# A change to a kernel

A Trainium2 kernel in Tile for eight cores. Each change is traced through the code before it is run; then its result is given, and at the end why.

## The inputs

From the reference program:

~~~python
D_MODEL = 2048
BATCH = 1
SEQ = 512
DEPTH = 1
CHUNK = 64
D_SSM = D_MODEL
SSM_HEAD_DIM = 64
SSM_HEADS = D_SSM // SSM_HEAD_DIM
SSM_GROUPS = 8
HEADS_PER_GROUP = SSM_HEADS // SSM_GROUPS
D_STATE = 128
SSM_CONV = 4
D_XBC = D_SSM + 2 * SSM_GROUPS * D_STATE
NORM_GROUPS = 8
D_CONV = D_MODEL
CONV_GROUPS = 32
CONFORMER_KERNEL = 31
D_MIX = D_SSM + D_CONV
SPLITS = [D_SSM, D_SSM + D_XBC, D_SSM + D_XBC + SSM_HEADS,
          D_SSM + D_XBC + SSM_HEADS + D_CONV, D_SSM + D_XBC + SSM_HEADS + 2 * D_CONV]
D_IN = D_SSM + D_XBC + SSM_HEADS + 3 * D_CONV
EPS = 1e-5
kernel_name = "hybrid_ssd_conformer_conv_trunk"
_first_inputs = setup_float32
_narrow_inputs = setup_float32
~~~

The reference program's inputs, by name, type and shape, before any split over the cores:

~~~text
x: bfloat16 [1, 512, 2048]
norm_w: bfloat16 [1, 2048]
w_in: bfloat16 [1, 2048, 12320]
ssm_conv_w: bfloat16 [1, 4, 4096]
ssm_conv_b: bfloat16 [1, 4096]
dt_bias: bfloat16 [1, 32]
a_log: bfloat16 [1, 32]
d_skip: bfloat16 [1, 32]
ssm_norm_w: bfloat16 [1, 2048]
conf_conv_w: bfloat16 [1, 31, 2048]
conf_conv_b: bfloat16 [1, 2048]
ln_w: bfloat16 [1, 2048]
ln_b: bfloat16 [1, 2048]
w_out: bfloat16 [1, 4096, 2048]
final_norm_w: bfloat16 [2048]
~~~

## The kernel

This version passes the check below.

~~~python
import concourse.bass as bass
from concourse import mybir
from concourse.libnrt import (
    PhysicalAddress,
    get_dma_mask_from_physical,
    logical_to_physical_core_id,
)
AX = ("core_a", "core_b", "hbm")
BF = mybir.dt.bfloat16
F32 = mybir.dt.float32
ACT = mybir.ActivationFunctionType
OP = mybir.AluOpType
EPS = 1e-5
def input_shard_spec():
    return {
        "dt_bias": (None, AX),
        "a_log": (None, AX),
        "d_skip": (None, AX),
        "ssm_norm_w": (None, AX),
        "conf_conv_w": (None, None, AX),
        "conf_conv_b": (None, AX),
        "ln_w": (None, AX),
        "ln_b": (None, AX),
        "w_out": (None, None, AX),
        "final_norm_w": (AX,),
    }
def kernel(tc, ins, outs):
    nc = tc.nc
    out = outs[0]
    pid = nc.sync.partition_id()
    pida = nc.scalar.partition_id()
    pidp = nc.gpsimd.partition_id()
    groups = [list(range(8))]
    x = ins["x"]
    w_in = ins["w_in"]
    import contextlib
    with contextlib.ExitStack() as st:
        const = st.enter_context(tc.sbuf_pool(name="const", bufs=1))
        work = st.enter_context(tc.sbuf_pool(name="work", bufs=2))
        psum = st.enter_context(tc.psum_pool(name="psum", bufs=1))
        dram = st.enter_context(tc.tile_pool(name="dram", bufs=1, space=bass.MemoryType.DRAM))
        man = contextlib.ExitStack()
        ET = mybir.EngineType
        man.enter_context(tc.manual_schedule(engines={ET.Activation, ET.PE, ET.DVE, ET.SP}))
        def acc(name):
            return psum.tile([128, 512], F32, name=name, tag="acc", bufs=4)
        def tpp(shape, dt, name):
            return psum.tile(shape, dt, name=name, tag="tp", bufs=2)
        def aux(shape, dt, name):
            return psum.tile(shape, dt, name=name, tag="aux", bufs=2)
        nwt = const.tile([16, 128], BF, name="nwt")
        nc.gpsimd.dma_start(out=nwt[:], in_=ins["norm_w"][0, :].rearrange("(a b) -> a b", b=128))
        ident = const.tile([128, 128], BF, name="ident")
        nc.gpsimd.memset(ident[:], 0.0)
        nc.gpsimd.affine_select(
            out=ident[:], in_=ident[:], compare_op=OP.not_equal, fill=1.0, base=0,
            pattern=[[-1, 128]], channel_multiplier=1,
        )
        xT = const.tile([128, 16, 512], BF, name="xT", tag="big")
        w_cv = const.tile([128, 16, 256], BF, name="w_cv", tag="w0")
        w_ca = const.tile([128, 16, 256], BF, name="w_ca", tag="w1")
        w_x = const.tile([128, 16, 256], BF, name="w_x", tag="w_x")
        w_B = const.tile([128, 16, 128], BF, name="w_B", tag="w_B")
        w_C = const.tile([128, 16, 128], BF, name="w_C", tag="w_C")
        w_z = const.tile([128, 16, 256], BF, name="w_z", tag="w_z")
        w_cg = const.tile([128, 16, 256], BF, name="w_cg", tag="w_cg")
        w_dt = const.tile([128, 16, 4], BF, name="w_dt")
        wo = const.tile([128, 32, 256], BF, name="wo", tag="big")
        xres = const.tile([128, 4, 256], BF, name="xres")
        bc4 = const.tile([128, 3, 4], BF, name="bc4")
        fw = const.tile([128, 256], BF, name="fw")
        prm = const.tile([92, 128], BF, name="prm")
        def wload(tile_, col, n, k0, k1, eng=nc.sync):
            src = w_in[0, k0 * 128 : k1 * 128, bass.ds(col, n)]
            eng.dma_start(
                out=tile_[:, k0:k1, :], in_=src.rearrange("(k p) n -> p k n", p=128)
            )
        scw, scb = ins["ssm_conv_w"], ins["ssm_conv_b"]
        nc.scalar.preload_act_table_set("natural_log_exp_and_others")
        for a in range(0, 16, 2):
            nc.sync.dma_start_transpose(out=xT[:, a : a + 2, :], in_=x[0, :, a * 128 : (a + 2) * 128])
            q, eng = (pida, nc.scalar) if a < 8 else (pid, nc.sync)
            wload(w_cv, q * 256 + 6176, 256, a, a + 2, eng)
            wload(w_ca, q * 256 + 8224, 256, a, a + 2, eng)
        wload(w_dt, pid * 4 + 6144, 4, 0, 16)
        wload(w_B, pid * 128 + 4096, 128, 0, 16)
        wload(w_C, pid * 128 + 5120, 128, 0, 16)
        wload(w_x, pid * 256 + 2048, 256, 0, 16)
        wload(w_z, pid * 256, 256, 0, 16)
        epst = const.tile([128, 1], F32, name="epst")
        warm = const.tile([128, 512], BF, name="warm", tag="Eall")
        nc.vector.memset(warm[:], 0.0)
        nc.vector.memset(epst[:], EPS)
        wps = aux([128, 512], F32, "wps")
        for i in range(5):
            nc.tensor.matmul(wps[:], warm[:, 0:128], warm[:], start=True, stop=True)
        D32 = const.tile([128, 32], BF, name="D32")
        with nc.allow_low_precision("0/1 masks"):
            nc.vector.tensor_reduce(
                D32[:], ident[:].rearrange("p (b m) -> p m b", b=4), mybir.AxisListType.X, OP.add
            )
        identf = const.tile([128, 128], F32, name="identf")
        nc.gpsimd.memset(prm[32:64, :], 0.0)
        cwi = ins["conf_conv_w"]
        for s_ in range(4):
            n = 8 - s_ // 3
            nc.gpsimd.dma_start(
                out=prm[0 : 8 * n, 32 * s_ : 32 * s_ + 32],
                in_=cwi[0, s_ : 4 * n - 3 + s_ : 4, :].rearrange("q (g c) -> q g c", g=8),
            )
        for r0, nm in ((0, "conf_conv_b"), (2, "ssm_norm_w"), (4, "ln_w"), (6, "ln_b")):
            nc.gpsimd.dma_start(
                out=prm[80 + r0 : 82 + r0, :], in_=ins[nm][0, :].rearrange("(a b) -> a b", b=128)
            )
        for q, nm in enumerate(("dt_bias", "a_log", "d_skip")):
            nc.gpsimd.dma_start(out=bc4[:, q, :], in_=ins[nm][0:1, :].broadcast_to([128, 4]))
        for lo, col_, n in (
            (0, pidp * 256, 256), (256, pidp * 128 + 2048, 128), (384, pidp * 128 + 3072, 128)
        ):
            nc.gpsimd.dma_start(
                out=prm[64 + lo // 32 : 64 + (lo + n) // 32, :].rearrange("g (s c) -> g s c", s=4),
                in_=scw[0, :, bass.ds(col_, n)].rearrange("s (g c) -> g s c", c=32),
            )
            nc.gpsimd.dma_start(
                out=prm[88 + lo // 128 : 88 + (lo + n) // 128, :],
                in_=scb[0, bass.ds(col_, n)].rearrange("(a b) -> a b", b=128),
            )
        nc.gpsimd.tensor_copy(identf[:], ident[:])
        onesf = const.tile([128, 128], F32, name="onesf")
        nc.gpsimd.memset(onesf[:], 1.0)
        onesb = const.tile([128, 32], BF, name="onesb")
        nc.gpsimd.memset(onesb[:], 1.0)
        triuf = const.tile([128, 128], F32, name="triuf")
        nc.gpsimd.memset(triuf[:], 1.0)
        nc.gpsimd.affine_select(
            out=triuf[:], in_=triuf[:], compare_op=OP.is_ge, fill=0.0, base=0,
            pattern=[[1, 128]], channel_multiplier=-1,
        )
        onesg = const.tile([128, 128], BF, name="onesg")
        nc.gpsimd.memset(onesg[:], 1.0 / 256.0)
        onesq = const.tile([128, 128], BF, name="onesq")
        nc.gpsimd.memset(onesq[:], 2.0**-11)
        ones8 = const.tile([128, 128], BF, name="ones8")
        nc.gpsimd.memset(ones8[:], 1.0 / 2048.0)
        triub = const.tile([128, 128], BF, name="triub")
        nc.gpsimd.tensor_copy(triub[:], triuf[:])
        glu = [const.tile([128, 544], BF, name=f"glu{c}") for c in range(2)]
        pre = [const.tile([128, 515], BF, name=f"pre{i}") for i in range(4)]
        for c in range(2):
            nc.gpsimd.memset(glu[c][:, 0:30], 0.0)
            nc.gpsimd.memset(glu[c][:, 542:544], 0.0)
        for i in range(4):
            nc.gpsimd.memset(pre[i][:, 0:3], 0.0)
        gld = dram.tile([256, 544], BF, name="gld")
        prd = [dram.tile([256, 515], BF, name=f"prd{i}") for i in range(2)]
        stall = const.tile([128, 2, 512], BF, name="stall")
        nc.gpsimd.memset(stall[:], 0.0)
        ev_s = const.tile([128, 2, 8, 512], BF, name="ev_s")
        wS = const.tile([128, 80], BF, name="wS")
        PT = const.tile([128, 12], F32, name="PT")
        def col(i):
            return PT[:, i : i + 1]
        nwp = tpp([128, 16], BF, "nwp")
        nc.tensor.transpose(nwp[:], nwt[:], ident[0:16, 0:16])
        nw = const.tile([128, 16], F32, name="nw")
        nc.vector.tensor_copy(nw[:], nwp[:])
        for i in range(1):
            nc.tensor.matmul(wps[:], warm[:, 0:128], warm[:], start=True, stop=True)
        uT = const.tile([128, 16, 512], BF, name="uT", tag="uT")
        g1 = [acc(f"g1_{i}") for i in range(4)]
        dtp = aux([128, 4, 4], F32, "dtp")
        sq = const.tile([128, 16, 512], BF, name="sq", tag="ev_c")
        def scale(kt):
            nc.vector.tensor_scalar(uT[:, kt, :], xT[:, kt, :], nw[:, kt : kt + 1], None, OP.mult)
        def square(kt):
            if kt % 2 or kt < 3:
                nc.vector.tensor_tensor(sq[:, kt, :], xT[:, kt, :], xT[:, kt, :], OP.mult)
            else:
                nc.scalar.activation(sq[:, kt, :], xT[:, kt, :], ACT.Square)
            if kt % 2:
                nc.vector.tensor_tensor(sq[:, kt - 1, :], sq[:, kt - 1, :], sq[:, kt, :], OP.add)
                if kt > 1:
                    nc.vector.tensor_tensor(sq[:, 0, :], sq[:, 0, :], sq[:, kt - 1, :], OP.add)
        rtok = const.tile([128, 4], F32, name="rtok")
        rbc = const.tile([128, 512], F32, name="rbc")
        def rms():
            msb = tpp([128, 512], F32, "msb")
            rtp = aux([128, 4], F32, "rtp")
            nc.tensor.matmul(msb[:], onesq[:], sq[:, 0, :], start=True, stop=True)
            for t in range(4):
                nc.tensor.matmul(
                    rtp[:, t : t + 1], sq[:, 0, t * 128 : (t + 1) * 128], onesq[:, 0:1], start=True, stop=True
                )
            nc.scalar.activation(rtok[:], rtp[:], ACT.Ln, bias=epst[:])
            nc.scalar.activation(rtok[:], rtok[:], ACT.Exp, scale=-0.5)
            nc.scalar.activation(rbc[:], msb[:], ACT.Ln, bias=epst[:])
            nc.scalar.activation(rbc[:], rbc[:], ACT.Exp, scale=-0.5)
        Sw = const.tile([128, 80, 32], BF, name="Sw")
        def filters():
            wsp = tpp([128, 92], F32, "wsp")
            nc.tensor.matmul(wsp[:], prm[:], ident[0:92, 0:92], start=True, stop=True)
            nc.vector.tensor_copy(PT[:], wsp[:, 80:92])
            nc.vector.tensor_scalar(wS[:, 0:64], wsp[:, 0:64], 0.5, None, OP.mult)
            nc.vector.tensor_copy(wS[:, 64:80], wsp[:, 64:80])
            for a, b in ((64, 80), (0, 32), (32, 64)):
                nc.gpsimd.tensor_tensor(
                    Sw[:, a:b, :], D32[:].unsqueeze(1).broadcast_to([128, b - a, 32]),
                    wS[:, a:b].unsqueeze(2).broadcast_to([128, b - a, 32]), OP.mult,
                )
        def dt_mm(kt):
            for t in range(4):
                nc.tensor.matmul(
                    dtp[:, t, :], uT[:, kt, t * 128 : (t + 1) * 128], w_dt[:, kt, :],
                    start=kt == 0 and t == 0, stop=kt == 15, skip_group_check=True,
                )
        def g1_order(kt):
            if kt < 2:
                return [(k, 2 * kt + i) for k in range(2) for i in range(2)]
            return [(kt, i) for i in range(4)]
        for kt in range(3):
            scale(kt)
        for kt in range(3):
            square(kt)
        for kt in range(16):
            if kt + 3 < 16:
                scale(kt + 3)
            if kt + 3 < 16:
                square(kt + 3)
            if kt == 14:
                rms()
            for k, i in g1_order(kt):
                nc.tensor.matmul(
                    g1[i][:], (w_cv, w_ca)[i // 2][:, k, (i % 2) * 128 : (i % 2 + 1) * 128], uT[:, k, :],
                    start=k == 0, stop=k == 15,
                )
            for k in {12: range(0, 5), 13: range(5, 10), 14: range(10, 16)}.get(kt, ()):
                dt_mm(k)
            if kt == 10:
                filters()
        def wo_load(q):
            nc.sync.dma_start(
                out=wo[:, 8 * q : 8 * q + 8, :],
                in_=ins["w_out"][0, q * 1024 : (q + 1) * 1024, :].rearrange("(k p) n -> p k n", p=128),
            )
        hdt = const.tile([128, 4, 4], F32, name="hdt")
        nc.vector.tensor_tensor(hdt[:], dtp[:], rtok[:].unsqueeze(2).broadcast_to([128, 4, 4]), OP.mult)
        nc.vector.tensor_tensor(hdt[:], hdt[:], bc4[:, 0:1, :].broadcast_to([128, 4, 4]), OP.add)
        ab = const.tile([128, 4, 4], F32, name="ab")
        nc.vector.scalar_tensor_tensor(ab[:], hdt[:], -1.0, hdt[:], OP.mult, OP.min)
        relu = const.tile([128, 4, 4], F32, name="relu")
        nc.vector.tensor_scalar(relu[:], hdt[:], 0.0, None, OP.max)
        ea = const.tile([128, 4], F32, name="ea")
        nc.scalar.activation(ea[:], bc4[:, 1, :], ACT.Exp)
        ex = const.tile([128, 4, 4], F32, name="ex")
        nc.scalar.activation(ex[:], ab[:], ACT.Exp)
        nc.scalar.activation(ex[:], ex[:], ACT.Ln, bias=1.0)
        G = const.tile([128, 8, 540], BF, name="G", tag="G")
        cvss, ths = [], []
        def evac_a(c):
            cas = work.tile([128, 512], BF, name="cas", tag="cas", bufs=2)
            nc.vector.tensor_tensor(cas[:], g1[2 + c][:], rbc[:], OP.mult)
            th = work.tile([128, 512], BF, name="th", tag="b", bufs=3)
            nc.scalar.activation(th[:], cas[:], ACT.Tanh, scale=0.5)
            ths.append(th)
        def evac_b(c):
            cvs = work.tile([128, 512], BF, name="cvs", tag="cvs", bufs=2)
            nc.vector.tensor_tensor(cvs[:], g1[c][:], rbc[:], OP.mult)
            cvss.append(cvs)
        nc.scalar.preload_act_table_set("silu_and_others")
        evac_a(0)
        dt = const.tile([128, 4, 4], F32, name="dt")
        nc.vector.tensor_tensor(dt[:], relu[:], ex[:], OP.add)
        adt = const.tile([128, 4, 4], F32, name="adt")
        nc.vector.scalar_tensor_tensor(
            adt[:], dt[:], -1.0, ea[:].unsqueeze(1).broadcast_to([128, 4, 4]), OP.mult, OP.mult
        )
        pad = const.tile([128, 4, 4], F32, name="pad")
        nc.vector.memset(pad[:, 0, :], 0.0)
        nc.vector.tensor_copy(pad[:, 1, :], adt[:, 0, :])
        nc.vector.tensor_tensor(pad[:, 2, :], adt[:, 0, :], adt[:, 1, :], OP.add)
        nc.vector.tensor_tensor(pad[:, 3, :], pad[:, 2, :], adt[:, 2, :], OP.add)
        evac_a(1)
        dsk = const.tile([128, 2], F32, name="dsk")
        nc.vector.tensor_copy(dsk[0:64, :], bc4[0:64, 2, 0:4:2])
        nc.vector.tensor_copy(dsk[64:128, :], bc4[64:128, 2, 1:4:2])
        dgD = const.tile([128, 2, 128], BF, name="dgD")
        for c in range(2):
            nc.gpsimd.tensor_scalar(dgD[:, c, :], ident[:], dsk[:, c : c + 1], None, OP.mult)
        def proj(w, lo, name, hooks={}, a=None):
            a = acc(name) if a is None else a
            for kt in range(16):
                if kt in hooks:
                    hooks[kt]()
                nc.tensor.matmul(
                    a[:], w[:, kt, lo : lo + 128], uT[:, kt, :], start=kt == 0, stop=kt == 15
                )
            return a
        G4 = [const.tile([128, 2, 4, 512], BF, name=f"G4_{i}", tag=f"w{i}") for i in range(2)]
        def pxbc(i, hooks={}):
            w, lo = ((w_B, 0), (w_C, 0), (w_x, 0), (w_x, 128))[i]
            a = proj(w, lo, f"pxbc{i}", hooks, tpp([128, 512], F32, "pB") if i == 0 else None)
            nc.vector.tensor_tensor(pre[i][:, 3:515], a[:], rbc[:], OP.mult)
            nc.sync.dma_start(out=prd[i // 2][(i % 2) * 128 : (i % 2 + 1) * 128, :], in_=pre[i][:])
            if i == 1:
                for s_ in range(4):
                    nc.sync.dma_start(
                        out=G4[0][32 * s_ : 32 * s_ + 32, :, :, :].rearrange("c i g t -> c (i g) t"),
                        in_=prd[0][:, s_ : s_ + 512].rearrange("(g c) t -> c g t", g=8),
                    )
            elif i == 2:
                Gload(0)
                Gload(1)
            elif i == 3:
                for i_ in range(2):
                    for s_ in range(4):
                        nc.sync.dma_start(
                            out=G4[1][32 * s_ : 32 * s_ + 32, i_],
                            in_=prd[1][i_ * 128 : (i_ + 1) * 128, s_ : s_ + 512].rearrange("(g c) t -> c g t", g=4),
                        )
                Gload(2)
                Gload(3)
        def Gload(s_):
            nc.sync.dma_start(
                out=G[32 * s_ : 32 * s_ + 32, :, :],
                in_=gld[:, s_ : s_ + 540].rearrange("(g c) t -> c g t", g=8),
            )
        xbc = [const.tile([128, 512], BF, name=f"xbc{i}") for i in range(4)]
        def conv4(i):
            k = (2, 3, 0, 1)[i]
            a = acc(f"c4_{i}")
            for g in range(4):
                nc.tensor.matmul(
                    a[32 * g : 32 * g + 32, :], Sw[:, 64 + 4 * k + g, :], G4[i // 2][:, i % 2, g, :],
                    start=True, stop=True, tile_position=(0, 32 * g),
                )
            nc.scalar.activation(xbc[i][:], a[:], ACT.Silu, bias=col(8 + k))
        aps = aux([128, 16], F32, "aps")
        acs = const.tile([128, 16], F32, name="acs")
        nacs = const.tile([128, 16], F32, name="nacs")
        aT = const.tile([16, 128], F32, name="aT")
        aTd = dram.tile([16, 128], F32, name="aTd")
        abc = const.tile([128, 16, 128], F32, name="abc", tag="ev_c")
        def cum():
            nc.tensor.matmul(aps[:], triuf[:], adt[:].rearrange("p i h -> p (i h)"), start=True, stop=False)
            nc.tensor.matmul(aps[:], onesf[:], pad[:].rearrange("p i h -> p (i h)"), start=False, stop=True)
            nc.vector.tensor_copy(acs[:], aps[:])
            nc.vector.tensor_scalar(nacs[:], acs[:], -1.0, None, OP.mult)
        def cumT():
            atp = aux([16, 128], F32, "atp")
            nc.tensor.transpose(atp[:], acs[:], identf[:])
            nc.vector.tensor_copy(aT[:], atp[:])
            nc.scalar.dma_start(out=aTd[:], in_=aT[:])
        def glu_mul(c):
            nc.vector.scalar_tensor_tensor(
                glu[c][:, 30:542], ths[c][:], 1.0, cvss[c][:], OP.add, OP.mult
            )
            nc.sync.dma_start(out=gld[c * 128 : (c + 1) * 128, :], in_=glu[c][:])
        def spread():
            nc.scalar.preload_act_table_set("natural_log_exp_and_others")
            nc.scalar.dma_start(
                out=abc[:].rearrange("p c l -> p (c l)"),
                in_=aTd[:].rearrange("c l -> (c l)").unsqueeze(0).broadcast_to([128, 2048]),
            )
        pxbc(
            0,
            {
                5: cum, 4: lambda: evac_b(0), 9: cumT, 8: lambda: glu_mul(0),
                10: lambda: (evac_b(1), glu_mul(1)), 11: spread,
            },
        )
        pxbc(1)
        Eall = const.tile([128, 5120], BF, name="Eall", tag="Eall")
        Ed = Eall[:, 0:2048].rearrange("p (h i l) -> p h i l", h=4, i=4)
        Eo, eo = [], 2048
        for i in range(3):
            n = (3 - i) * 512
            Eo.append(Eall[:, eo : eo + n].rearrange("p (h l) -> p h l", h=4))
            eo += n
        def decay(h):
            sd = work.tile([128, 4, 128], F32, name="sd", tag="f", bufs=4)
            for t in range(4):
                b_ = nacs[:, 4 * t + h : 4 * t + h + 1]
                nc.vector.tensor_scalar(sd[:, t, :], abc[:, 4 * t + h, :], b_, 0.0, OP.add, OP.min)
                if t < 3:
                    nc.scalar.activation(
                        Eo[t][:, h, :].rearrange("p (i l) -> p i l", l=128), abc[:, 4 * t + 4 + h :: 4, :],
                        ACT.Exp, bias=b_,
                    )
            nc.scalar.activation(Ed[:, h], sd[:], ACT.Exp)
        pxbc(2)
        for h in range(4):
            decay(h)
        nc.scalar.preload_act_table_set("silu_and_others")
        pxbc(3)
        wload(w_cg, pid * 256 + 10272, 256, 0, 16)
        for q in range(4):
            wo_load(q)
        nc.sync.dma_start(
            out=xres[:], in_=x[0, :, bass.ds(pid * 256, 256)].rearrange("(t p) n -> p t n", p=128)
        )
        nc.sync.dma_start(
            out=fw[:], in_=ins["final_norm_w"][:].unsqueeze(0).broadcast_to([128, 256])
        )
        cc = [const.tile([128, 512], BF, name=f"cc{c}") for c in range(2)]
        cq = [const.tile([128, 512], BF, name=f"cq{c}") for c in range(2)]
        yyt = const.tile([128, 2, 2, 512], BF, name="yyt", tag="w_B")
        yc, ys = yyt[:, 0], yyt[:, 1]
        stat = const.tile([64, 2, 512], BF, name="stat", tag="w_C")
        cst = contextlib.ExitStack()
        def conv31(c, a, hooks={}):
            for q in range(8):
                if q in hooks:
                    hooks[q]()
                for g in range(4):
                    nc.tensor.matmul(
                        a[32 * g : 32 * g + 32, :], Sw[:, 8 * q + 4 * c + g, :],
                        G[:, 4 * c + g, 4 * q : 4 * q + 512],
                        start=q == 0, stop=q == 7, tile_position=(0, 32 * g),
                    )
        def evac31(c):
            nc.vector.tensor_scalar(cc[c][:], a31[c][:], col(c), None, OP.add)
            nc.vector.tensor_tensor(cq[c][:], cc[c][:], cc[c][:], OP.mult)
        cl = ev_c = None
        def stats(mid):
            nonlocal cl, ev_c
            sp = aux([64, 512], F32, "sp")
            for q in range(2):
                nc.tensor.matmul(
                    sp[32 * q : 32 * q + 32, :], onesb[:], csq[q][:], start=True, stop=True,
                    tile_position=(0, 32 * q),
                )
            nc.scalar.copy(stat[:, 0, :], sp[:])
            mid()
            nc.vector.tensor_tensor(stat[:, 1, :], sp[:], stat[:, 0, :], OP.subtract)
            ev_c = const.tile([128, 2, 8, 512], BF, name="ev_c", tag="ev_c")
            cl = cst.enter_context(
                tc.collective(
                    replica_groups=groups, shared_outs=[stall[:], ev_s[:], ev_c[:]], sems=5
                )
            )
            s_st = cl.sems[0]
            inc = 0
            for k in range(2):
                for q in range(2):
                    inc += cl.remote_dma_broadcast_einops(
                        stall[32 * k : 32 * k + 8, q], stat[32 * q : 32 * q + 1, k], remote_sem=s_st,
                        repeat="R p f -> S (R p) f",
                    )
            cl.wait_inc(s_st, inc, acquire=[stall[:]])
        def gate(a, nm, c):
            tmp = work.tile([128, 512], F32, name="ztmp", tag="zf", bufs=2)
            nc.vector.tensor_tensor(tmp[:], a[:], rbc[:], OP.mult)
            s = const.tile([128, 512], BF, name=f"s{nm}{c}")
            nc.scalar.activation(s[:], tmp[:], ACT.Silu)
            return s
        cbs = []
        def scores(i):
            n = (4 - i) * 128
            cp = (tpp, tpp, aux, aux)[i]([128, 512], F32, "cp")
            nc.tensor.matmul(
                cp[:, 0:n], BT[:, i * 128 : (i + 1) * 128], CT[:, i * 128 : 512], start=True, stop=True
            )
            cb = const.tile([128, n], BF, name=f"cb{i}")
            nc.vector.tensor_tensor(cb[:, 0:128], cp[:, 0:128], triub[:], OP.mult)
            if i < 3:
                nc.scalar.copy(cb[:, 128:n], cp[:, 128:n])
            cbs.append(cb)
        def mask(i):
            n = (4 - i) * 128
            eng = nc.vector if i else nc.gpsimd
            if i < 3:
                eng.tensor_tensor(
                    Eo[i], Eo[i], cbs[i][:, 128:n].unsqueeze(1).broadcast_to([128, 4, n - 128]), OP.mult,
                )
            nc.vector.tensor_tensor(
                Ed[:, :, i, :], Ed[:, :, i, :],
                cbs[i][:, 0:128].unsqueeze(1).broadcast_to([128, 4, 128]), OP.mult,
            )
        def sm(a, b):
            def f():
                for i in a:
                    scores(i)
                for i in b:
                    mask(i)
            return f
        def conv4x():
            conv4(2)
            conv4(3)
        xdt = []
        def xps():
            for i in range(4):
                xp = (tpp, aux)[i % 2]([128, 256], BF, "xp")
                for c in range(2):
                    nc.tensor.transpose(
                        xp[:, c * 128 : (c + 1) * 128], xs[c][:, i * 128 : (i + 1) * 128], ident[:]
                    )
                xd = const.tile([128, 4, 64], BF, name=f"xd{i}")
                nc.vector.tensor_tensor(
                    xd[:], xp[:].rearrange("p (h d) -> p h d", h=4),
                    dt[:, i, :].unsqueeze(2).broadcast_to([128, 4, 64]), OP.mult,
                )
                xdt.append(xd)
        pz0 = proj(w_z, 0, "pz0")
        conv4(0)
        conv4(1)
        sz = [gate(pz0, "z", 0)]
        BT, CT = xbc[0], xbc[1]
        xs = xbc[2:4]
        pz1 = proj(w_z, 128, "pz1", {7: sm((0, 1), (0,)), 9: conv4x, 11: sm((2, 3), (1, 2, 3))})
        a31 = [acc(f"c31_{c}") for c in range(2)]
        yps = [acc(f"yps{c}") for c in range(2)]
        conv31(0, a31[0], {2: xps})
        sz.append(gate(pz1, "z", 1))
        evac31(0)
        def ymm():
            for c in range(2):
                nc.tensor.matmul(yps[c][:], dgD[:, c, :], xs[c][:], start=True, stop=False)
            def diag(i, h, last):
                c, o = h // 2, (h % 2) * 64
                nc.tensor.matmul(
                    yps[c][o : o + 64, i * 128 : (i + 1) * 128], xdt[i][:, h, :], Ed[:, h, i, :],
                    start=False, stop=last,
                )
            def off(i, h, last):
                c, o = h // 2, (h % 2) * 64
                nc.tensor.matmul(
                    yps[c][o : o + 64, (i + 1) * 128 : 512], xdt[i][:, h, :], Eo[i][:, h, :],
                    start=False, stop=last,
                )
            for i in (1, 2, 3, 0):
                for h in range(4):
                    diag(i, h, False)
                    if 0 < i < 3:
                        off(i, h, False)
            for h in range(4):
                off(0, h, True)
        conv31(1, a31[1])
        evac31(1)
        csq = [work.tile([128, 512], BF, name="csq", tag="cas", bufs=2) for _ in range(2)]
        for q, src in enumerate((cc, cq)):
            nc.vector.tensor_tensor(csq[q][:], src[0][:], src[1][:], OP.add)
        ymm()
        gall = [None, const.tile([128, 7 * 259], F32, name="gall1", tag="Eall")]
        nc.gpsimd.memset(gall[1][:], 0.0)
        nc.scalar.preload_act_table_set("natural_log_exp_and_others")
        gps = tpp([128, 512], F32, "gps")
        gr = work.tile([128, 512], F32, name="gr", tag="zf", bufs=2)
        y1t = const.tile([128, 2, 512], F32, name="y1t", tag="w1")
        var = const.tile([128, 512], F32, name="var", tag="w_x")
        yqs = []
        def y1(c):
            nc.vector.tensor_tensor(y1t[:, c, :], yps[c][:], sz[c][:], OP.mult)
            yq = work.tile([128, 512], BF, name="yq", tag="b2", bufs=2)
            nc.scalar.activation(yq[:], y1t[:, c, :], ACT.Square)
            yqs.append(yq)
        def stats_y():
            stats(lambda: (y1(0), y1(1)))
            nc.vector.tensor_tensor(yqs[0][:], yqs[0][:], yqs[1][:], OP.add)
        gall[0] = const.tile([128, 2, 7, 129], F32, name="gall0", tag="G")
        nc.gpsimd.memset(gall[0][:], 0.0)
        gat = [gall[0][:, 0], gall[0][:, 1], gall[1][:, 0:903].rearrange("p (r w) -> p r w", r=7)]
        gat3 = gall[1][:, 903:1813].rearrange("p (r h w) -> p r h w", r=7, h=2)
        def gn_mm():
            nc.tensor.matmul(gps[:], onesg[:], yqs[0][:], start=True, stop=True)
            nc.scalar.activation(gr[:], gps[:], ACT.Ln, bias=epst[:])
        acg = [proj(w_cg, 0, "pcg0", {1: stats_y, 11: gn_mm})]
        nc.scalar.activation(gr[:], gr[:], ACT.Exp, scale=-0.5)
        s_s0, s_s1, s_c0, s_c1 = cl.sems[1:5]
        for c in range(2):
            nc.vector.scalar_tensor_tensor(
                ys[:, c, :], y1t[:, c, :], col(2 + c), gr[:], OP.mult, OP.mult
            )
            inc_s = cl.remote_dma_broadcast_einops(
                ev_s[:, c], ys[:, c, :], remote_sem=(s_s0, s_s1)[c], repeat="R p f -> S p R f"
            )
        for c in range(2):
            cl.wait_inc((s_s0, s_s1)[c], inc_s, acquire=[ev_s[:, c]])
        ctmps = []
        def evac_g(c):
            tmp = work.tile([128, 512], F32, name="ctmp", tag="f", bufs=4)
            nc.vector.tensor_tensor(tmp[:], acg[c][:], rbc[:], OP.mult)
            ctmps.append(tmp)
        evac_g(0)
        n0 = [work.tile([128, 512], F32, name="n0", tag="f", bufs=4) for c in range(2)]
        def ln_mm():
            mps = aux([128, 512], F32, "mps")
            eps_ = aux([128, 512], F32, "eps_")
            for q, o in enumerate((mps, eps_)):
                nc.tensor.matmul(o[:], ones8[:], stall[:, q, :], start=True, stop=True)
            mu2 = work.tile([128, 512], F32, name="mu2", tag="zf", bufs=2)
            nc.scalar.activation(mu2[:], mps[:], ACT.Square)
            nc.vector.scalar_tensor_tensor(var[:], mu2[:], -1.0, eps_[:], OP.mult, OP.add)
            nc.vector.tensor_scalar(var[:], var[:], 0.0, None, OP.max)
            for c in range(2):
                nc.vector.tensor_tensor(n0[c][:], cc[c][:], mps[:], OP.subtract)
            nc.scalar.activation(var[:], var[:], ACT.Ln, bias=epst[:])
            nc.scalar.activation(var[:], var[:], ACT.Exp, scale=-0.5)
            nc.scalar.preload_act_table_set("silu_and_others")
        acg.append(proj(w_cg, 128, "pcg1", {1: ln_mm}))
        sls = []
        def lnorm(c):
            nc.vector.tensor_tensor(n0[c][:], n0[c][:], var[:], OP.mult)
            sl = work.tile([128, 512], BF, name="sl", tag="b", bufs=3)
            nc.scalar.activation(sl[:], n0[c][:], ACT.Silu, scale=col(4 + c), bias=col(6 + c))
            sls.append(sl)
        def cgate(c):
            sg = const.tile([128, 512], BF, name=f"scg{c}")
            nc.scalar.activation(sg[:], ctmps[c][:], ACT.Silu)
            nc.vector.tensor_tensor(yc[:, c, :], sls[c][:], sg[:], OP.mult)
            return cl.remote_dma_broadcast_einops(
                ev_c[:, c], yc[:, c, :], remote_sem=(s_c0, s_c1)[c], repeat="R p f -> S p R f"
            )
        lnorm(0)
        evac_g(1)
        cgate(0)
        lnorm(1)
        inc = cgate(1)
        nc.scalar.preload_act_table_set("natural_log_exp_and_others")
        for c in range(2):
            cl.wait_inc((s_c0, s_c1)[c], inc, acquire=[ev_c[:, c]])
        ops = [acc(f"ops{t}")[:, 0:256] for t in range(3)]
        ops3 = [acc("ops3")[:, 0:128], tpp([128, 512], F32, "ops3b")[:, 0:128]]
        def oproj(o, q, t, lo, n):
            ev = (ev_s, ev_c)[q // 2]
            for r in range(8):
                nc.tensor.matmul(
                    o, ev[:, q % 2, r, t * 128 : (t + 1) * 128],
                    wo[:, (q // 2) * 16 + r * 2 + q % 2, lo : lo + n],
                    start=q == 0 and r == 0, stop=q == 3 and r == 7,
                )
        for qt in "00 01 02 03 10 11 12 20 21 30 31 22 32".split():
            q, t = int(qt[0]), int(qt[1])
            if t < 3:
                oproj(ops[t], q, t, 0, 256)
            else:
                for h in range(2):
                    oproj(ops3[h], q, t, h * 128, 128)
        for h in range(2):
            for q in (1, 2, 3):
                oproj(ops3[h], q, 3, h * 128, 128)
        cst.close()
        with tc.collective(replica_groups=groups, shared_outs=[gall[0][:], gall[1][:]], sems=4) as cg_:
            owns, sss, rss = [], [], []
            for t in range(4):
                owns.append(const.tile([128, 129 + t // 3], F32, name=f"own{t}"))
                sss.append(const.tile([128, 1], F32, name=f"sso{t}"))
                rss.append(const.tile([128, 1], F32, name=f"rs{t}"))
            def rank0(arm):
                r = arm.logical % 8
                base = arm.logical - r
                ph = [
                    logical_to_physical_core_id(base + q, arm.node_id_4, trn_type="TRN2") for q in range(8)
                ]
                return r, ph
            own3 = owns[3][:].rearrange("p (h w) -> p h w", h=2)
            def comp(t, lo=0, n=256, o=None, dst=None):
                o = ops[t] if o is None else o
                dst = owns[t] if dst is None else dst
                hb = work.tile([128, n], F32, name="hb", tag="cas", bufs=2)
                nc.vector.tensor_tensor(hb[:], o, xres[:, t, lo : lo + n], OP.add)
                hq = work.tile([128, n], BF, name="hq", tag="hq", bufs=2)
                nc.scalar.activation(hq[:], hb[:], ACT.Square, accum_out=dst[:, n // 2 : n // 2 + 1])
                nc.vector.tensor_tensor(dst[:, 0 : n // 2].bitcast(BF), hb[:], fw[:, lo : lo + n], OP.mult)
            def half(h):
                comp(3, h * 128, 128, ops3[h], own3[:, h])
            def trig(t):
                for arm in tc.SwitchCoreId([ET.Pool], n=128):
                    r, ph = rank0(arm)
                    if r:
                        pa0 = PhysicalAddress.from_phys(ph[0])
                        cg_.remote_dma(
                            gat[t][:, r - 1, :] if t < 3 else gat3[:, r - 1], owns[t][:] if t < 3 else own3,
                            remote_sem=cg_.sems[t], pid=pa0.pnc, routing_id=pa0.rid,
                            dma_engine_mask=get_dma_mask_from_physical(arm.pa.phys, ph[0]),
                        )
                    elif t == 0:
                        cg_.wait_entry_barrier(synchronizes=[gall[0][:], gall[1][:]])
            def norm(t):
                for arm in tc.SwitchCoreId([ET.Pool], n=128):
                    r, ph = rank0(arm)
                    if r == 0:
                        tot = sum(
                            bin(get_dma_mask_from_physical(ph[q], ph[0])).count("1") for q in range(1, 8)
                        )
                        cg_.wait_inc(cg_.sems[t], tot, acquire=[gat[t] if t < 3 else gat3])
                if t < 3:
                    nc.vector.tensor_scalar(sss[t][:], owns[t][:, 128:129], 1.0 / 2048.0, EPS, OP.mult, OP.add)
                else:
                    nc.vector.tensor_tensor(sss[3][:], own3[:, 0, 64:65], own3[:, 1, 64:65], OP.add)
                    nc.vector.tensor_scalar(sss[3][:], sss[3][:], 1.0 / 2048.0, EPS, OP.mult, OP.add)
                s8 = work.tile([128, 1], F32, name="s8")
                if t < 3:
                    nc.vector.tensor_reduce(
                        s8[:], gat[t][:, :, 128:129].rearrange("p r o -> p (r o)"),
                        mybir.AxisListType.X, OP.add,
                    )
                else:
                    nc.vector.tensor_reduce(
                        s8[:], gat3[:, :, :, 64:65].rearrange("p r h o -> p (r h o)"),
                        mybir.AxisListType.X, OP.add,
                    )
                nc.scalar.activation(rss[t][:], s8[:], ACT.Ln, scale=1.0 / 2048.0, bias=sss[t][:])
                nc.scalar.activation(rss[t][:], rss[t][:], ACT.Exp, scale=-0.5)
            def store(t, parts):
                ot = const.tile([128, 8, 256], BF, name="ot", tag=("w0", "w1", "w_z", "w_cg")[t])
                def view(a, b):
                    if t < 3:
                        return ot[:, a:b], gat[t][:, a - 1 : b - 1, 0:128].bitcast(BF)
                    return (
                        ot[:, a:b].rearrange("p r (h w) -> p r h w", h=2),
                        gat3[:, a - 1 : b - 1, :, 0:64].bitcast(BF),
                    )
                def by_act(a, b):
                    o, g = view(a, b)
                    nc.scalar.activation(o, g, ACT.Copy, scale=rss[t][:])
                def by_dve(a, b):
                    o, g = view(a, b)
                    nc.vector.tensor_scalar(o, g, rss[t][:], None, OP.mult)
                if t < 3:
                    nc.scalar.activation(
                        ot[:, 0], owns[t][:, 0:128].bitcast(BF), ACT.Copy, scale=rss[t][:]
                    )
                    by_dve(1, 7)
                    by_act(7, 8)
                else:
                    nc.scalar.activation(
                        ot[:, 0].rearrange("p (h w) -> p h w", h=2), own3[:, :, 0:64].bitcast(BF),
                        ACT.Copy, scale=rss[t][:],
                    )
                    by_dve(1, 3)
                    by_dve(3, 7)
                    by_act(7, 8)
                with tc.If(pid == 0):
                    for a, b in parts:
                        nc.sync.dma_start(
                            out=out[0, t * 128 : (t + 1) * 128, a * 256 : b * 256],
                            in_=ot[:, a:b].rearrange("p r n -> p (r n)"),
                        )
            comp(0)
            trig(0)
            comp(1)
            trig(1)
            comp(2)
            norm(0)
            trig(2)
            store(0, ((0, 8),))
            half(0)
            norm(1)
            half(1)
            trig(3)
            store(1, ((0, 8),))
            norm(2)
            store(2, ((0, 8),))
            norm(3)
            store(3, ((0, 3), (3, 8)))
        man.close()
~~~

## The check

Each version is built for the chip and then run in the instruction-level simulator with its race detector on. The run must end, and the outputs must be finite and agree with the reference within bounds. A version can fail by a data race, a semaphore race, a deadlock, NaN or inf, wrong values, a read of memory that it has not written, or a refusal by the build. The simulator fills memory that was never written with NaN and refuses most reads of bytes that still belong to an earlier tile. Tile gives a tile its slot at its first write; tiles of one tag take their slots in the order in which the code first writes them, while other ready work may be reordered; a deadlock over slots is found when the kernel is built.

## Change 1, to the kernel above

~~~diff
--- before.py
+++ after.py
@@ -640,11 +640,14 @@
                 oproj(ops3[h], q, 3, h * 128, 128)
         cst.close()
         with tc.collective(replica_groups=groups, shared_outs=[gall[0][:], gall[1][:]], sems=4) as cg_:
-            owns, sss, rss = [], [], []
+            owns = []
             for t in range(4):
-                owns.append(const.tile([128, 129 + t // 3], F32, name=f"own{t}"))
-                sss.append(const.tile([128, 1], F32, name=f"sso{t}"))
-                rss.append(const.tile([128, 1], F32, name=f"rs{t}"))
+                if t == 0:
+                    own01 = const.tile([128, 2, 129], F32, name="own01")
+                owns.append(own01[:, t] if t < 2 else const.tile([128, 129 + t // 3], F32, name=f"own{t}"))
+            sso = const.tile([128, 4], F32, name="sso")
+            rs = const.tile([128, 4], F32, name="rs")
+            s8 = const.tile([128, 4], F32, name="s8")
             def rank0(arm):
                 r = arm.logical % 8
                 base = arm.logical - r
@@ -663,17 +666,19 @@
                 nc.vector.tensor_tensor(dst[:, 0 : n // 2].bitcast(BF), hb[:], fw[:, lo : lo + n], OP.mult)
             def half(h):
                 comp(3, h * 128, 128, ops3[h], own3[:, h])
+            dsts = {1: gall[0], 2: gat[2], 3: gat3}
             def trig(t):
                 for arm in tc.SwitchCoreId([ET.Pool], n=128):
                     r, ph = rank0(arm)
                     if r:
                         pa0 = PhysicalAddress.from_phys(ph[0])
                         cg_.remote_dma(
-                            gat[t][:, r - 1, :] if t < 3 else gat3[:, r - 1], owns[t][:] if t < 3 else own3,
+                            gall[0][:, :, r - 1, :] if t == 1 else dsts[t][:, r - 1],
+                            (own01[:], owns[2][:], own3)[t - 1],
                             remote_sem=cg_.sems[t], pid=pa0.pnc, routing_id=pa0.rid,
                             dma_engine_mask=get_dma_mask_from_physical(arm.pa.phys, ph[0]),
                         )
-                    elif t == 0:
+                    elif t == 1:
                         cg_.wait_entry_barrier(synchronizes=[gall[0][:], gall[1][:]])
             def norm(t):
                 for arm in tc.SwitchCoreId([ET.Pool], n=128):
@@ -682,25 +687,37 @@
                         tot = sum(
                             bin(get_dma_mask_from_physical(ph[q], ph[0])).count("1") for q in range(1, 8)
                         )
-                        cg_.wait_inc(cg_.sems[t], tot, acquire=[gat[t] if t < 3 else gat3])
-                if t < 3:
-                    nc.vector.tensor_scalar(sss[t][:], owns[t][:, 128:129], 1.0 / 2048.0, EPS, OP.mult, OP.add)
+                        cg_.wait_inc(cg_.sems[t], tot, acquire=[dsts[t][:] if t == 1 else dsts[t]])
+                if t == 1:
+                    nc.vector.tensor_scalar(
+                        sso[:, 0:2], own01[:, :, 128:129].rearrange("p t o -> p (t o)"), 1.0 / 2048.0, EPS, OP.mult, OP.add
+                    )
+                elif t == 2:
+                    nc.vector.tensor_scalar(sso[:, 2:3], owns[2][:, 128:129], 1.0 / 2048.0, EPS, OP.mult, OP.add)
                 else:
-                    nc.vector.tensor_tensor(sss[3][:], own3[:, 0, 64:65], own3[:, 1, 64:65], OP.add)
-                    nc.vector.tensor_scalar(sss[3][:], sss[3][:], 1.0 / 2048.0, EPS, OP.mult, OP.add)
-                s8 = work.tile([128, 1], F32, name="s8")
-                if t < 3:
+                    nc.vector.tensor_tensor(sso[:, 3:4], own3[:, 0, 64:65], own3[:, 1, 64:65], OP.add)
+                    nc.vector.tensor_scalar(sso[:, 3:4], sso[:, 3:4], 1.0 / 2048.0, EPS, OP.mult, OP.add)
+                if t == 1:
                     nc.vector.tensor_reduce(
-                        s8[:], gat[t][:, :, 128:129].rearrange("p r o -> p (r o)"),
+                        s8[:, 0:2], gall[0][:, :, :, 128:129].rearrange("p t r o -> p t (r o)"),
+                        mybir.AxisListType.X, OP.add,
+                    )
+                elif t == 2:
+                    nc.vector.tensor_reduce(
+                        s8[:, 2:3], gat[2][:, :, 128:129].rearrange("p r o -> p (r o)"),
                         mybir.AxisListType.X, OP.add,
                     )
                 else:
                     nc.vector.tensor_reduce(
-                        s8[:], gat3[:, :, :, 64:65].rearrange("p r h o -> p (r h o)"),
+                        s8[:, 3:4], gat3[:, :, :, 64:65].rearrange("p r h o -> p (r h o)"),
                         mybir.AxisListType.X, OP.add,
                     )
-                nc.scalar.activation(rss[t][:], s8[:], ACT.Ln, scale=1.0 / 2048.0, bias=sss[t][:])
-                nc.scalar.activation(rss[t][:], rss[t][:], ACT.Exp, scale=-0.5)
+                for u in (0, 1) if t == 1 else (t,):
+                    nc.scalar.activation(
+                        rs[:, u : u + 1], s8[:, u : u + 1], ACT.Ln, scale=1.0 / 2048.0, bias=sso[:, u : u + 1]
+                    )
+                lo = 0 if t == 1 else t
+                nc.scalar.activation(rs[:, lo : t + 1], rs[:, lo : t + 1], ACT.Exp, scale=-0.5)
             def store(t, parts):
                 ot = const.tile([128, 8, 256], BF, name="ot", tag=("w0", "w1", "w_z", "w_cg")[t])
                 def view(a, b):
@@ -712,20 +729,20 @@
                     )
                 def by_act(a, b):
                     o, g = view(a, b)
-                    nc.scalar.activation(o, g, ACT.Copy, scale=rss[t][:])
+                    nc.scalar.activation(o, g, ACT.Copy, scale=rs[:, t : t + 1])
                 def by_dve(a, b):
                     o, g = view(a, b)
-                    nc.vector.tensor_scalar(o, g, rss[t][:], None, OP.mult)
+                    nc.vector.tensor_scalar(o, g, rs[:, t : t + 1], None, OP.mult)
                 if t < 3:
                     nc.scalar.activation(
-                        ot[:, 0], owns[t][:, 0:128].bitcast(BF), ACT.Copy, scale=rss[t][:]
+                        ot[:, 0], owns[t][:, 0:128].bitcast(BF), ACT.Copy, scale=rs[:, t : t + 1]
                     )
                     by_dve(1, 7)
                     by_act(7, 8)
                 else:
                     nc.scalar.activation(
                         ot[:, 0].rearrange("p (h w) -> p h w", h=2), own3[:, :, 0:64].bitcast(BF),
-                        ACT.Copy, scale=rss[t][:],
+                        ACT.Copy, scale=rs[:, t : t + 1],
                     )
                     by_dve(1, 3)
                     by_dve(3, 7)
@@ -737,19 +754,17 @@
                             in_=ot[:, a:b].rearrange("p r n -> p (r n)"),
                         )
             comp(0)
-            trig(0)
             comp(1)
             trig(1)
+            norm(1)
+            store(0, ((0, 8),))
             comp(2)
-            norm(0)
             trig(2)
-            store(0, ((0, 8),))
+            store(1, ((0, 8),))
             half(0)
-            norm(1)
+            norm(2)
             half(1)
             trig(3)
-            store(1, ((0, 8),))
-            norm(2)
             store(2, ((0, 8),))
             norm(3)
             store(3, ((0, 3), (3, 8)))
~~~

### Trace

1. The diff, hunk by hunk.
   - Tiles: `own0` and `own1` become `own01` [128,2,129] F32, with `owns[0]` and `owns[1]` as its slices. The four `sso{t}` become `sso` [128,4], the four `rs{t}` become `rs` [128,4], and the work tile `s8` becomes a const tile [128,4].
   - `trig`: a `dsts` map is added. `trig(1)` sends `own01[:]` into `gall[0][:, :, r - 1, :]`, and the entry barrier moves from t == 0 to t == 1.
   - `norm`: `norm(1)` waits on `sems[1]`, acquires all of `gall[0]`, and computes columns 0 and 1. `norm(2)` and `norm(3)` use columns 2 and 3.
   - `store`: scales come from `rs[:, t : t + 1]`.
   - Call order: `trig(0)` and `norm(0)` go. The order becomes comp 0, comp 1, trig 1, norm 1, store 0, comp 2, trig 2, store 1, half 0, norm 2, half 1, trig 3, store 2, norm 3, store 3.

2. Tiles and names. At t=0 `own01` is made and `own01[:, 0]` appended. At t=1 `own01[:, 1]` is appended. At t=2 and t=3 tiles of width 129 and 130 are appended. `own3` views `owns[3][:]` as [128,2,65], as before. Does `comp` accept a slice where a tile stood? It indexes `dst[:, n // 2 : n // 2 + 1]` and `dst[:, 0 : n // 2].bitcast(BF)`; on [128,129] these give column 128 and 128 F32 words, or 256 BF elements, matching `fw[:, 0:256]`. `half` already passes the slice `own3[:, h]` through the same lines. Storage falls: eight small scalar tiles and two work slots become three tiles, and 2×129 words stay 258 words. This place closes.

3. Who writes `own01` before the send? `comp(0)` writes words 0..127 of row 0 through `tensor_tensor` and word 128 through `accum_out`. `comp(1)` does the same for row 1. The source `own01[:]` covers exactly those 258 words, and both calls precede `trig(1)`. The Pool DMA has to wait for DVE and ACT; the read names the tile itself, so Tile's tracked dependencies cover it. Nothing writes `own01` afterwards; `store` only reads. There is no unwritten read and no overwrite of a source in flight.

4. Shapes and target bytes of the merged send. `gall[0]` is [128,2,7,129]. For r=1 the destination is index 0: words 0..128 and 903..1031. For r=4 it is words 387..515 and 1290..1418. For r=7 it is words 774..902 and 1677..1805. Each is [128,2,129], equal to the source. Could two senders overlap? The runs start at 129(r−1) and 903+129(r−1), each 129 long, so they are disjoint across r and end at 1805 of 0..1805. The Trainium skill's DMA page takes partitions from dim 0 only; here dim 0 is the 128 partitions and later dims stay inside the row of 1806 words. In bounds, with no element named twice.

5. Semaphore values. Formerly each of `sems[0..3]` received one remote DMA per sender. Now `sems[1]`, `sems[2]` and `sems[3]` receive one per sender, and `sems[0]` none. `tot` sums the popcounts of the masks for q=1..7, and the senders use the same mask function with `(arm.pa.phys, ph[0])`. Does a transfer twice as large post more increments? The skill's DMA page says each participating engine's last descriptor does the +1, so the count follows engines, not bytes; `trig(3)` already sends a 3-D pattern under the same count. No wait names `sems[0]`, since `norm(0)` is gone. One wait per semaphore with a full total means no increment from elsewhere can satisfy it. Allocating four and using three is not refused by any printed line.

6. Entry barrier. Which call now comes first on core 0? `trig(1)`, whose `elif t == 1` runs `wait_entry_barrier(synchronizes=[gall[0][:], gall[1][:]])`. No earlier remote traffic into either tile remains, because `trig(0)` is not called. The two Pool memsets of `gall` precede the barrier, and the barrier names both tiles. The memsets also precede the opening of the collective, whose `shared_outs` names both tiles, so remote writes cannot land before the zeros.

7. Landing before reading. `norm(1)` acquires `dsts[1][:]`, that is `gall[0][:]`, both halves. `tensor_reduce` then reads `gall[0][:, :, :, 128:129]` as [128,2,7] and writes `s8[:, 0:2]`, one sum per t over the innermost 7. `store(0)` and `store(1)` read `gat[0]` and `gat[1]`, both inside the acquired bytes. `norm(2)` acquires `gat[2]` and `norm(3)` acquires `gat3`, words 0..902 and 903..1812 of `gall[1]`, which do not meet. On cores other than 0 the memset zeros are read, so values stay finite.

8. Scalars. `sso[:, 0:2]` is own/2048 + EPS, from stride-129 words 128 and 257. Ln runs for u=0 and u=1 with that column as bias and scale 1/2048, then Exp over `rs[:, 0:2]` with −0.5. For t=2, `lo` = 2 and the slice is `rs[:, 2:3]`; for t=3 it is `rs[:, 3:4]`. Every column is written before its use: `s8` 0:2, 2:3, 3:4 and `sso` likewise. All operands are F32 in SBUF, the bias is [128,1], and one reduce has one input. These are legal for VectorE and ScalarE, and the result equals the old formula.

9. Order and deadlock. On core 0, DVE and ACT stall in `norm(1)` until cores 1..7 send. Those sends need only `comp(0)`, `comp(1)` and the barrier. `norm(2)` stands after `trig(2)` and before `half(1)`; senders reach `trig(2)` after `comp(2)`, and their own norm blocks contain no wait. `norm(3)` follows `trig(3)`. Does holding `comp(2)` behind `store(0)` retain a slot somebody needs? `ops[2]` stays in its accumulator bank and no later tile asks for an `acc` slot. The `hb` tiles in `cas` and the `hq` tiles are still written in the order 0, 1, 2, half 0, half 1. The `ot` tiles take `w0`, `w1`, `w_z`, `w_cg` in unchanged order, and their earlier holders, `G4_0`, `y1t`, `w_z` and `w_cg`, have finished use. No cycle appears.

10. Stores. `store(1)` now follows `comp(2)` and `trig(2)`, with `rs` column 1 set in `norm(1)`. `store(2)` follows `norm(2)`, and `store(3)` follows `norm(3)`. The output rows t*128 are unchanged. Writing `rs` column 2 while column 0 or 1 is read touches different words.

11. Weighing. No fault was met. The riskiest new access is the strided remote write into `gall[0][:, :, r - 1, :]`; it is closed by the disjoint ranges, by the barrier in `trig(1)`, and by `acquire` over all of `gall[0]` before the reduce. What remains is whether the collective's builder accepts a strided target and an unused semaphore, which the printed lines do not contradict. The forecast is a pass.

Verdict before the run: it passes the check (chance of passing: 83 in 100).

### Result

The version was refused by the build.

~~~text
AssertionError: expected contiguous dims after the partition dim: ap=[[1806, 128], [903, 2], [1, 129]]
~~~

## Trying a fix

The build wants everything after the partition dim to be one contiguous run. The printed pattern has pitch 1806, which is 2·7·129, the row of `gall[0]`; then two blocks 903 = 7·129 words apart, each of 129 words. That is `gall[0][:, :, r - 1, :]`, the target of the merged send in `trig(1)`, the line that set the refusal off. The old target `gat[t][:, r - 1, :]` was one run of 129 words; the merge joined two tokens' records lying seven senders apart. The source `own01[:]` is one run of 258 words, and `gat3[:, r - 1]` one of 130, so neither shares the slip. The repair has to put each sender's two records side by side: `gall[0]` ordered sender first. Splitting the send would undo the merge.

~~~diff
--- before.py
+++ after.py
@@ -557,7 +557,7 @@
             stats(lambda: (y1(0), y1(1)))
             nc.vector.tensor_tensor(yqs[0][:], yqs[0][:], yqs[1][:], OP.add)
-        gall[0] = const.tile([128, 2, 7, 129], F32, name="gall0", tag="G")
+        gall[0] = const.tile([128, 7, 2, 129], F32, name="gall0", tag="G")
         nc.gpsimd.memset(gall[0][:], 0.0)
-        gat = [gall[0][:, 0], gall[0][:, 1], gall[1][:, 0:903].rearrange("p (r w) -> p r w", r=7)]
+        gat = [gall[0][:, :, 0], gall[0][:, :, 1], gall[1][:, 0:903].rearrange("p (r w) -> p r w", r=7)]
         gat3 = gall[1][:, 903:1813].rearrange("p (r h w) -> p r h w", r=7, h=2)
         def gn_mm():
@@ -674,5 +674,5 @@
                         pa0 = PhysicalAddress.from_phys(ph[0])
                         cg_.remote_dma(
-                            gall[0][:, :, r - 1, :] if t == 1 else dsts[t][:, r - 1],
+                            dsts[t][:, r - 1],
                             (own01[:], owns[2][:], own3)[t - 1],
                             remote_sem=cg_.sems[t], pid=pa0.pnc, routing_id=pa0.rid,
@@ -700,5 +700,5 @@
                 if t == 1:
                     nc.vector.tensor_reduce(
-                        s8[:, 0:2], gall[0][:, :, :, 128:129].rearrange("p t r o -> p t (r o)"),
+                        s8[:, 0:2], gall[0][:, :, :, 128:129].rearrange("p r t o -> p t (r o)"),
                         mybir.AxisListType.X, OP.add,
                     )
~~~

For sender r the target becomes words 258(r−1) to 258r−1, one run that matches `own01[:]`, disjoint across senders and ending at 1805. Size, semaphores and the acquired tile stay as they were. The reduce now walks r at step 258 and t at step 129; `gat[0]` and `gat[1]` become strided reads with contiguous records, which `bitcast` should accept. The remaining risk is a later fault that the refusal hid, such as the unused `sems[0]`. A pass is likely. Chance of passing: 85 in 100.

The patched version passed the check.

The run confirms that a sender-first `gall[0]` satisfies the build and that the outputs agree; the patched version was not run on a chip. The patch cures the fault: the send itself has changed, and the merge stays whole. It gives up no overlap or order. The four changed lines, in three hunks, were tested together only, so none is proven alone. The unused `sems[0]` did not hinder the pass, and no other printed place needs mending.

## Why change 1 failed

`remote_dma` takes a destination in SBUF, as here, only if its dims after the partition dim form one contiguous run, and the build asserts this; whether the source is tested too is not shown. The rule comes from the message. Before the change each send filled one sender's record of one tile, which was always a single run, so the order of the outer dims of `gall[0]` did not matter.

On a chip. The build refuses this version, so no program exists and nothing reaches a chip.

The trace in hindsight. Step 4 failed. It computed the two runs for r=1, "words 0..128 and 903..1031", which is the gap that was refused. It then asked only about overlap and bounds and closed with "In bounds, with no element named twice". It assumed that a remote DMA accepts any strided target that stays inside the row.

Step 5 came near the place, though only for the semaphore count: "`trig(3)` already sends a 3-D pattern". For the shape, that comparison shows a difference: `gat3[:, r - 1]` has steps 65 and 1, which join into one run. Every remote target in the tail of the passing kernel was one run per partition, and the merged one was the first with a gap. That could have marked the place as the risk, though the assertion is not printed in the kernel.

Step 11 named the right access and the right doubt, "whether the collective's builder accepts a strided target", then let it pass as uncontradicted. Its other doubt, the unused semaphore, was harmless: the patched version keeps it and passes.

Step 9's "DVE and ACT stall in `norm(1)`" holds only as their dependent reads waiting: `wait_inc` itself holds no engine here.

To carry over. When a change gives a `remote_dma` a new destination, as a merge of two sends does, write out the destination's [step, count] pairs after slicing, and check that the dims after the partition dim form one contiguous run; disjoint and in-bounds targets are not enough.
